# A change to a kernel

A Trainium2 kernel in raw Bass. Each change is traced through the code before it is run; then its result is given, and at the end why.

## The inputs

From the reference program:

~~~python
D_MODEL = 1024
BATCH = 1
SEQ = 512
DEPTH = 2
GRID_W = 64
CTX_LEN = 256
ROPE_THETA = 10000.0
EPS = 1e-6
NEG_INF = -1e30
Q_BLOCK = 128
D_FF = 4 * D_MODEL
MLA_HEADS = 8
MLA_NOPE = 64
MLA_ROPE = 32
MLA_V = 64
MLA_Q_RANK = 256
MLA_KV_RANK = 128
MLA_SCALE = (MLA_NOPE + MLA_ROPE) ** -0.5
DIFF_HEADS = 4
DIFF_HD = 64
DIFF_SCALE = DIFF_HD ** -0.5
GQA_HEADS = 8
GQA_KV_HEADS = 2
GQA_GROUP = GQA_HEADS // GQA_KV_HEADS
GQA_HD = 64
NA_HEADS = 8
NA_HD = 64
NA_WIN_ROWS = 8
NA_WIN_COLS = 16
NA_COL_CHUNK = 16
NA_COL_BAND = NA_COL_CHUNK + NA_WIN_COLS
HEAD_SCALE = GQA_HD ** -0.5
EVEN_SPLITS = (MLA_Q_RANK, MLA_KV_RANK, MLA_ROPE,
               DIFF_HEADS * 2 * DIFF_HD, DIFF_HEADS * 2 * DIFF_HD, DIFF_HEADS * 2 * DIFF_HD)
EVEN_IN = sum(EVEN_SPLITS)
EVEN_MIX = MLA_HEADS * MLA_V + DIFF_HEADS * 2 * DIFF_HD
ODD_IN = sum(ODD_SPLITS)
ODD_MIX = GQA_HEADS * GQA_HD + NA_HEADS * NA_HD
kernel_name = 'hybrid_flow_backbone'
_drawn_inputs = setup_inputs
def setup_inputs(seed: int = 0) -> dict:
    key = jax.random.key(seed)
    ks = jax.random.split(key, 22)
    n_even, n_odd = (DEPTH + 1) // 2, DEPTH // 2
    f32 = jnp.float32
    nrm = lambda k, shape: jax.random.normal(k, shape, f32)
    lin = lambda k, shape, fan_in: nrm(k, shape) * fan_in ** -0.5
    gain = lambda k, shape: 1.0 + 0.02 * nrm(k, shape)
    return {
        'x': nrm(ks[0], (BATCH, SEQ, D_MODEL)),
        'c': nrm(ks[1], (BATCH, D_MODEL)),
        'ctx': nrm(ks[2], (BATCH, CTX_LEN, D_MODEL)),
        'c_ctx': nrm(ks[3], (D_MODEL,)),
        'w_ada': lin(ks[4], (DEPTH, D_MODEL, 6 * D_MODEL), D_MODEL),
        'b_ada': 0.01 * nrm(ks[5], (DEPTH, 6 * D_MODEL)),
        'norm_g': gain(ks[6], (DEPTH, 4, D_MODEL)),
        'w_ff1': lin(ks[7], (DEPTH, D_MODEL, D_FF), D_MODEL),
        'w_ff2': lin(ks[8], (DEPTH, D_FF, D_MODEL), D_FF),
        'w_in_even': lin(ks[9], (n_even, D_MODEL, EVEN_IN), D_MODEL),
        'w_out_even': lin(ks[10], (n_even, EVEN_MIX, D_MODEL), EVEN_MIX),
        'mla_q_norm': gain(ks[11], (n_even, MLA_Q_RANK)),
        'mla_w_uq': lin(ks[12], (n_even, MLA_Q_RANK, MLA_HEADS * (MLA_NOPE + MLA_ROPE)), MLA_Q_RANK),
        'mla_kv_norm': gain(ks[13], (n_even, MLA_KV_RANK)),
        'mla_w_ukv': lin(ks[14], (n_even, MLA_KV_RANK, MLA_HEADS * (MLA_NOPE + MLA_V)), MLA_KV_RANK),
        'diff_lambda': 0.1 * nrm(ks[15], (n_even, 4, DIFF_HD)),
        'diff_subln': gain(ks[16], (n_even, 2 * DIFF_HD)),
        'w_in_odd': lin(ks[17], (n_odd, D_MODEL, ODD_IN), D_MODEL),
        'w_out_odd': lin(ks[18], (n_odd, ODD_MIX, D_MODEL), ODD_MIX),
        'gqa_qk_norm': gain(ks[19], (n_odd, 2, GQA_HD)),
        'na_rpb': 0.1 * nrm(ks[20], (n_odd, NA_HEADS, 2 * NA_WIN_ROWS - 1, 2 * NA_WIN_COLS - 1)),
    }
def setup_inputs(seed=0):
    import zlib
    import numpy as np
    out = dict(_drawn_inputs(seed))
    spreads = {}
    factors = {'b_ada': 2.724,
     'mla_q_norm': 8.0,
     'mla_kv_norm': 8.0,
     'diff_subln': 18.868,
     'gqa_qk_norm': 8.0,
     'na_rpb': 8.0}
    for name, (base, spread) in spreads.items():
        noise = np.random.default_rng([zlib.crc32(name.encode()), seed]).standard_normal(out[name].shape)
        drawn = base * np.exp(spread * noise) if base else spread * noise
        out[name] = __import__('jax').numpy.asarray(drawn.astype(out[name].dtype))
    for name, factor in factors.items():
        out[name] = (out[name] * factor).astype(out[name].dtype)
    return out
~~~

## The kernel

This version passes the check below. Parts that the changes do not touch are left out, as marked.

~~~python
from contextlib import ExitStack
import numpy as np
import concourse.bass as bass
from concourse import mybir
F32 = mybir.dt.float32
F32R = mybir.dt.float32r
BF16 = mybir.dt.bfloat16
I32 = mybir.dt.int32
ALU = mybir.AluOpType
ACT = mybir.ActivationFunctionType
AX = mybir.AxisListType
P = 128
D = 1024
KT = D // P
SEQ, CTX = 512, 256
TOK = SEQ + CTX
NT, NTL = TOK // P, SEQ // P
DFF = 4 * D
# ... lines 19 to 22 left out
RSTD_GAIN = D ** 0.5 * ROOT_LEAD
# ... lines 24 to 40 left out
K_ID, K_ONE, K_SEL, K_END = 0, 128, 256, 258
# ... lines 42 to 49 left out
def even_jobs():
    at = {}
    for n, i in enumerate((6, 8, 10, 12)):
        at[i] = ("qr", n // 2, n % 2)
    for p in range(4):
        first = N_DIFF + 2 * NT * (p - 1)
        for n, i in enumerate((0, 2, 4, 6) if p else (2, 4, 6, 8)):
            at[first + i] = (("pq", "pk")[n % 2], p, n // 2)
    for n, i in enumerate((57, 59, 61, 63, 65, 67, 69, 71)):
        at[i] = ("dif", n % 4, n // 4)
    return at
def build(nc, x, ctx, cols, rows, consts, tables, na_bias, w_ada, w_ada_t, w_ff1, w_ff2, w_in_even,
# ... lines 62 to 89 left out
    with ExitStack() as stack:
        sem = lambda name: stack.enter_context(nc.semaphore(name))
        at = [1152]
        def place(name, shape, dt, offset=None):
            size = int(np.prod(shape[1:])) * (2 if dt == BF16 else 4)
            if offset is None:
                offset = at[0]
                at[0] += (size + 31) // 32 * 32
            return nc.alloc_sbuf_tensor_at(name, shape, dt, offset=offset)
# ... lines 99 to 102 left out
        H = at[0]
        h = place("h", [P, NT, D], F32)
        dq2 = place("dq2", [P, 8, TOK], F32R, H)
        A = at[0]
        ahi = place("ahi", [P, KT, TOK], F32R)
        alo = place("alo", [P, KT, TOK], F32R)
        B = at[0]
        xn = place("xn", [P, NT, D], F32)
        C = at[0]
        at[0] += 48 * KB
        first_raw = [place(f"first_raw{i}", [P, KT, UW], F32, where)
                     for i, where in enumerate([C, C + 8 * KB, C + 16 * KB, C + 32 * KB, B, B + 8 * KB, B + 16 * KB])]
# ... lines 115 to 123 left out
        cqT = place("cqT", [P, 2, TOK], F32, B)
        ckvT = place("ckvT", [P, TOK], F32, B + 6 * KB)
        stage = place("stage", [P, 2, NT, UW], F32, B + 12 * KB)
        vmla = place("vmla", [P, NT, 512], F32, B + 12 * KB)
# ... lines 128 to 135 left out
        gkhi = place("gkhi", [P, 2, TOK], F32R, B)
        gklo = place("gklo", [P, 2, TOK], F32R, B + 6 * KB)
# ... lines 138 to 151 left out
        na_lo = place("na_lo", [P, 4, SEQ], F32R, B + 16 * KB)
        G = at[0]
        gate = place("gate", [P, 2, D], F32)
        silu_rows = place("silu_rows", [P, 2, D], F32, G)
        silu_diag = place("silu_diag", [P, 4, 4, P], F32, C + 24 * KB)
        gate_first = place("gate_first", [P, 2, D], F32, A + 28 * KB)
        S2 = at[0]
        at[0] += 12 * KB
# ... lines 160 to 165 left out
        junk = place("junk", [P, D], BF16, S2 + 8 * KB)
# ... lines 167 to 170 left out
        K3 = at[0]
        krs = place("krs", [64, TOK], F32R)
        gated_last = place("gated_last", [P, D], F32, S2)
        ada_junk = place("ada_junk", [P, D], BF16, K3)
        ada_junk0 = place("ada_junk0", [P, D], BF16, C + 46 * KB)
        lam_prod = place("lam_prod", [P, P], F32, at[0] - 3 * KB)
        cross_at = {"t1": C + 12 * KB, "t2": C + 24 * KB, "t3": C + 36 * KB, "t4": C}
        cross_hi = {t: place(f"{t}_hi", [P, 4, HALF], F32R, at_) for t, at_ in cross_at.items()}
        cross_lo = {t: place(f"{t}_lo", [P, 4, HALF], F32R, at_ + 6 * KB) for t, at_ in cross_at.items()}
        cross_first = {t: place(f"{t}_first", [P, 4, HALF], F32, at_) for t, at_ in cross_at.items()}
        cross_sum = {t: place(f"{t}_sum", [P, 4, HALF], F32, at_ + 6 * KB) for t, at_ in cross_at.items()}
        up_sum = [place("up_sum0", [P, 4, UW], F32, B), place("up_sum1", [P, 4, UW], F32, B + 4 * KB)]
        snap = [place("snap0", [P, 2, HALF], F32, B + 16 * KB), place("snap1", [P, 2, HALF], F32, B + 19 * KB)]
        hs = place("hs", [P, 4, TOK], F32, S2)
        s3_block = place("s3_block", [P, 2, HALF], F32, H + 12 * KB)
        s2_block = place("s2_block", [P, 2, HALF], F32, H + 15 * KB)
        mod_raw = [place(f"mod_raw{i}", [P, 2, D], F32, where)
                   for i, where in enumerate((A + 12 * KB, A + 20 * KB, B + 8 * KB, A + 30 * KB, H))]
        mod_raw += [place(f"mod_raw{5 + i}", [P, D], F32, where) for i, where in enumerate((C + 24 * KB, C + 28 * KB, B + 8 * KB, S2, S2 + 4 * KB))]
        down_at = (1152, C + 16 * KB, C + 32 * KB, C)
        down_land = [[place(f"down_land{q}{u}", [P, 4, 512], F32, down_at[q] + 8 * u * KB) for u in range(2)] for q in range(4)]
        tok_hi = [place(f"tok_hi{i}", [P, 2, HALF], F32R, A + 6 * i * KB) for i in range(4)]
        tok_lo = [place(f"tok_lo{i}", [P, 2, HALF], F32R, A + (6 * i + 3) * KB) for i in range(4)]
        tok_in = [place(f"tok_in{i}", [P, 2, HALF], F32, where)
                  for i, where in enumerate((H + 18 * KB, H + 21 * KB, A + 24 * KB, A + 27 * KB))]
        gate01 = place("gate01", [P, 2, D], F32, C + 24 * KB)
        in_hi0 = place("in_hi0", [P, KT, UW], F32R, C + 40 * KB)
        in_lo0 = place("in_lo0", [P, KT, UW], F32R, C + 8 * KB)
        token_rows = nc.dram_tensor("token_rows", (FF_CHUNKS, 7, P, 2, HALF), F32, kind="Internal").ap()
        gate_rows = nc.dram_tensor("gate_rows", (4, KT, 2, P), F32, kind="Internal").ap()
        h_rows = nc.dram_tensor("h_rows", (P, NT, D), F32, kind="Internal").ap()
        token_hi = [ahi[:, 2 * j:2 * j + 2, SEQ:TOK] for j in range(4)]
        token_lo = [alo[:, 2 * j:2 * j + 2, SEQ:TOK] for j in range(4)]
        for j in range(3):
            token_hi.append(place(f"token_hi{j}", [P, 2, UW], F32R, C + (32 + 4 * j) * KB)[:, :, :])
            token_lo.append(place(f"token_lo{j}", [P, 2, UW], F32R, C + (34 + 4 * j) * KB)[:, :, :])
        ring_hi = [place(f"ring_hi{j}", [P, 2, 512], F32R, C + 8 * j * KB) for j in range(4)]
        ring_lo = [place(f"ring_lo{j}", [P, 2, 512], F32R, C + (8 * j + 4) * KB) for j in range(4)]
        weight_sum = [place("weight_sum0", [P, 2, 512], F32, G + 4 * KB), place("weight_sum1", [P, 2, 512], F32, C + 44 * KB)]
        relu1 = place("relu1", [P, 2, SEQ], F32, S2)
        hid = place("hid", [P, 4, SEQ], F32, S2 + 4 * KB)
        token_sum = place("token_sum", [P, 2, UW], F32, K3)
        acc1 = place("acc1", [P, 2, 512], F32, B + 16 * KB)
        acc6 = place("acc6", [P, 2, 512], F32, B + 20 * KB)
        acc7 = place("acc7", [P, 2, 512], F32, H + 16 * KB)
        kons = place("kons", [P, K_END], F32)
        tabs = place("tabs", [P, NTL, T_END], F32)
        colv = place("colv", [P, C_END], F32)
        rowv = place("rowv", [P, 384], F32)
        mods = place("mods", [P, 96, 2], F32)
        scl = place("scl", [P, 2, 2, KT, 2], F32)
        gcol = place("gcol", [P, 2, 2, KT, 2], F32)
        silu = place("silu", [P, KT, 2], F32)
        silu32 = place("silu32", [P, KT, 32], F32, C + 45 * KB)
        sexp = place("sexp", [P, 2 * KT], F32)
        subc = place("subc", [P, 1], F32)
        lamt = place("lamt", [P, 2], F32)
        neglam = place("neglam", [P, 1], F32)
        ss = place("ss", [P, 24], F32)
        parts_ss = place("parts_ss", [P, NT, 4], F32)
        chv = place("chv", [P, 24], F32)
        norm_rstd = place("norm_rstd", [P, 16], F32)
        cha = place("cha", [P, 24], F32)
        chy = place("chy", [P, 24], F32)
        rstd = place("rstd", [P, 24], F32)
        token = place("token", [P, 1], F32)
        nmax = place("nmax", [P, 4], F32)
        rsum = place("rsum", [P, 4], F32)
        rinv = place("rinv", [P, 4], F32)
        ratio = place("ratio", [P, 4], F32)
        diff_rinv = place("diff_rinv", [P, 2 * N_DIFF], F32, C + 47 * KB)
        nmax1, rsum1, rinv1 = chv, cha, chy
        assert at[0] <= 229344, at[0]
        ident = kons[:, K_ID:K_ID + P]
        ones = kons[:, K_ONE:K_ONE + P]
        group_sum = kons[:, K_SEL:K_SEL + 2]
        ps = stack.enter_context(nc.psum_tensor("ps", [P, 8 * 512], F32))
        bank = lambda b, n=512, rows=P: ps[0:rows, 512 * b:512 * b + n]
        s_raw = [sem("raw_loaded0"), sem("raw_loaded1")]
        s_first = [sem(f"first_raw_loaded{i}") for i in range(8)]
        s_small = sem("columns_loaded")
        s_kons = sem("constants_loaded")
# ... lines 253 to 328 left out
        s_mod = sem("mods_ready")
# ... lines 330 to 370 left out
        streams = {0: (0, 1), 1: (0,)}
# ... lines 372 to 378 left out
        norm_groups("pre10", NTL)
# ... lines 380 to 383 left out
        for k in range(KT):
            group(("pre10", k, 1))
        for u in range(len(ODD_KINDS)):
            for fs in inproj1[u]:
                group(("in1", u) + fs)
        norm_groups("pre11", NT)
        def stage_slot(layer, u):
            return (0 if u == 4 else u) % 2
        def is_split_group(name):
            return (name[0] == "in0" and (2 <= name[1] < 6 or name[1:3] == (1, 1))
                    or name[0] == "in1" and ODD_KINDS[name[1]] in ("gq", "gkv"))
        def copied_by_scalar(n):
            name = tg_list[n]
            if name[0] in ("pre01", "pre10", "pre11"):
                if name[0] in ("pre01", "pre11") and name[2] == 1:
                    return name[1] % 4 < 2
                return name[1] % 4 != 3 or name[0] == "pre10" and name[2] == 1
            return n % 2 == 0 and not is_split_group(name)
        def wait_group_copied(eng, n):
            if n < 0:
                return
            mine = copied_by_scalar(n)
            eng.wait_ge(s_tga if mine else s_tgd, sum(copied_by_scalar(i) == mine for i in range(n + 1)))
        def wait_groups_before(eng, n):
            for mine in (True, False):
                last = [i for i in range(n) if copied_by_scalar(i) == mine]
                if last:
                    wait_group_copied(eng, last[-1])
        def span(s):
            return slice(0, SEQ) if s == 0 else slice(SEQ, TOK)
        def tiles(s):
            return range(0, NTL) if s == 0 else range(NTL, NT)
        def last_halves(nt):
            return [(0, 0), (1, 0), (0, 1), (1, 1)] + [(t, half) for t in range(2, nt) for half in range(2)]
        def norm_tiles(tag, s):
            return range(2 * s, 2 * s + 2) if tag == "pre11" else tiles(s)
        def norm_rows(tag, t):
            if tag == "pre00":
                return h[:, t, :]
            return xn[:, t - NTL if tag == "pre10" and t >= NTL else t, :]
        def norm_span(tag, s):
            return slice(UW * s, UW * s + UW) if tag == "pre11" else span(s)
        W_IN0, W_OUT0, W_FF0 = 0, 8, 12
        W_IN1 = W_FF0 + 2
        W_OUT1 = W_IN1 + 9
        W_FF1 = W_OUT1 + 4
        G_IN0 = 0
        G_QR = G_IN0 + 8 * NT
        G_V = G_QR + NT
        G_OUT0 = G_V + NT
        G_IN1 = G_OUT0 + 2 * NT
        turned_two_later = {3: 0, 4: 1, 6: 4}
        turned_spans = {"nq": [slice(0, SEQ)], "nk": [slice(0, TOK // 2), slice(TOK // 2, TOK)]}
        in1_tiles = [0, NTL, 2, 2, NT, 4, 4, 0, NT]
        G_OUT1 = G_IN1 + sum(in1_tiles)
        G_END = G_OUT1 + 2 * NTL
        S_DIFF = 2 * N_DIFF
        S_TOTAL = S_DIFF + N_EVEN - N_DIFF
        V_TOTAL = N_DIFF + (N_EVEN - N_DIFF) // 2
        raw_of_unit = [r for r, l in enumerate(loads) if l[0] in ("s", "ff")]
        raw_of_ada = [r for r, l in enumerate(loads) if l[0] == "ada"]
        raw_of_adat = [r for r, l in enumerate(loads) if l[0] == "adat"]
        R_OUT0 = raw_of_unit[W_OUT0]
        bias_raw = [r for r, l in enumerate(loads) if l[0] == "bias"]
        job_count = 0
        job_index = {}
        for i in sorted(jobs):
            job_index[jobs[i]] = job_count
            job_count += 1
        def pre_squares_after(post, t, j):
            return {("post00", 2, 1): (0, 1), ("post00", 3, 1): (2, 3),
                    ("post10", 1, 1): (0, 1)}.get((post, t, j), ())
        sq_index = {}
        sq_list = ([("pre00", t) for t in range(NT)] + [("cq", t) for t in range(NT)]
                   + [("ckv", t) for t in range(NT)] + [("diffnorm", i) for i in range(24)])
        next_norm = {"post00": "pre01", "post01": "pre10", "post10": "pre11", "post11": None}
        for post, nt in (("post00", NT), ("post01", NT), ("post10", NTL), ("post11", NTL)):
# ... lines 461 to 478 left out
        NORM_READY = {"pre00": 0, "pre01": 3, "pre10": 6, "pre11": 9}
# ... lines 480 to 482 left out
        XN = {"pre00": 0, "pre01": 6, "pre10": 12, "pre11": 18}
        RES = {"00": 0, "01": 6, "10": 12, "11": 16}
        TS = {"pre00": 0, "pre01": 16, "pre10": 32, "pre11": 48}
        PRODUCTS_END = {"pre01": G_IN1, "pre11": G_END}
        POST = {"in0": 0, "qr": 6, "in1": 7}
        GATE_WRITTEN = {"post00": 16, "post01": 80, "post10": 80, "post11": 144}
        GATE_MOVED = {"post00": 48, "post01": 112, "post10": 128, "post11": 160}
# ... lines 490 to 524 left out
        def both_tiles(name, c):
            b = 512 * part_bank(name, c)
            return ps[:, b:b + 1024].rearrange("p (m n) -> p m n", m=2)[:, :, 0:HALF]
# ... lines 528 to 591 left out
        def down_product(i):
            b = 512 * down_bank(i)
            return ps[:, b:b + 3 * 512].rearrange("p (t n) -> p t n", t=3)
# ... lines 595 to 636 left out
        def product_sum(i):
            return {1: acc1[:, :, :], 2: xn[:, 0:2, 0:512], 3: xn[:, 0:2, 512:D], 4: xn[:, 2:4, 0:512],
                    5: xn[:, 2:4, 512:D], 6: acc6[:, :, :], 7: acc7[:, :, :]}[i]
# ... lines 640 to 714 left out
        def _(sp):
# ... lines 716 to 957 left out
            def modulation_half(k):
                if k < 3:
                    sp.wait_ge(s_res, RES["01"] + NT)
                    sp.wait_ge(s_tg, tg_index["pre10", KT - 1, 0] + 1)
# ... lines 962 to 965 left out
                src = w_ada_t[mod_units[MOD_DOWN + k // 2] - ADA_FIRST][:, D * (k % 2):D * (k % 2) + D]
# ... lines 967 to 1010 left out
            straight(R_OUT0, loads_ff0)
            ff_in_phases()
            input_loads()
            straight(loads_in1 + len(ODD_KINDS), loads_ff1)
            ff_by_blocks(loads_ff1, W_FF1)
            for t in range(NTL):
                sp.wait_ge(s_res, RES["11"] + t + 1)
                sp.dma_start(out[0, P * t:P * t + P, :], h[:, t, :]).then_inc(s_out, 16)
            sp.wait_ge(s_out, 16 * NTL)
        def wait_raw(eng, r):
            if r < 8:
                eng.wait_ge(s_first[r], 16)
            else:
                eng.wait_ge(s_raw[r % 2], 16 * (r // 2 - 3))
        def raw_slot(r):
            return first_raw[r % 7] if r < 8 else raw[r % 2]
        @block.tensor
        def _(pe):
            def transposes(name, parts):
                wait_group_copied(pe, tg_index[name] - 4)
                for col, rows_, src in parts:
                    b = 512 * group_bank(name)
                    last = pe.transpose(ps[0:rows_, b + col:b + col + P], src, ident)
                last.then_inc(s_tg, 1)
            def norm_transposes(tag, k, s):
                name = (tag, k, s)
                n = tg_index[name]
                pe.wait_ge(s_xn, XN[tag] + norm_tiles(tag, s)[-1] + 1)
                early = TURNED_EARLY.get(tag, 0)
                if s == 0 and k < early:
                    wait_groups_before(pe, tg_index[tag, 0, 0])
                elif tag in PRODUCTS_END and s == 0 and k < early + 4:
                    pe.wait_ge(s_gf, PRODUCTS_END[tag] - 3 + k - early)
                else:
                    wait_group_copied(pe, n - 4)
                b = 512 * group_bank(name)
                for i, t in enumerate(norm_tiles(tag, s)):
                    last = pe.transpose(ps[:, b + P * i:b + P * i + P], norm_rows(tag, t)[:, P * k:P * k + P], ident)
                last.then_inc(s_tg, 1)
            def norm_phase(tag, product, context=True):
                def step(k, s):
                    wait_split_activations(tag, k, s)
                    product(k, s)
                early = TURNED_EARLY.get(tag, 0)
                behind = 3 if early else 4
                for k in range(early, KT):
                    norm_transposes(tag, k, 0)
                    if k >= behind:
                        step(k - behind, 0)
                for k in range(KT - behind, 7 if context else KT):
                    step(k, 0)
                if not context:
                    return
                for k in range(KT):
                    norm_transposes(tag, k, 1)
                    if k == 1:
                        step(7, 0)
                    if k >= 4:
                        step(k - 4, 1)
                for k in range(4, KT):
                    step(k, 1)
            def wait_weights(w, k):
                if w in QUARTERED and k < 6:
                    pe.wait_ge(s_lo_part, 3 * QUARTERED[w] + k // 2 + 1)
                else:
                    pe.wait_ge(s_lo, w + 1)
            def normed(part, k, a):
                return (ahi, alo)[part][:, k, a]
            def first_products(w, g0, act, nt, order=range(KT)):
                def product(k, s):
                    wait_weights(w, k)
                    if w == W_IN1 and k == 0 and s == 0:
                        pe.wait_ge(s_dadd, len(DOWN_ADDS))
                    for t in tiles(s):
                        if t >= nt:
# ... lines 1086 to 1153 left out
            def side_job(job):
# ... lines 1155 to 1157 left out
                if kind == "qr":
                    pe.wait_ge(s_post, POST["qr"] + 1)
                    for i, tile_ in enumerate(tiles(t)):
                        last = pe.transpose(bank(7)[:, P * i:P * i + P], qstage[:, tile_, P * a:P * a + P], ident)
                elif kind == "dif":
                    pe.wait_ge(s_dn, tiles(t)[-1] + 1)
                    for i, tile_ in enumerate(tiles(t)):
                        last = pe.transpose(bank(7)[:, P * i:P * i + P], odiff[:, tile_, P * a:P * a + P], ident)
# ... lines 1166 to 1174 left out
            def even_attention(tail):
                def scores(i, part):
# ... lines 1177 to 1197 left out
                    for a, b in even_keys(t):
                        for n, (q, keys) in enumerate(passes[part]):
                            last = pe.matmul(ps[:, c0:c0 + b - a], q, keys[:, a:b], start=(n == 0),
# ... lines 1201 to 1203 left out
                def probs_t(i):
# ... lines 1205 to 1210 left out
                    for k in range(n + other):
                        dst = bank(4)[:, P * k:P * k + P] if k < n else bank(5)[:, P * (k - n):P * (k - n) + P]
                        last = pe.transpose(dst, src[:, P * k:P * k + P], ident)
# ... lines 1214 to 1256 left out
            def odd_attention(tail):
                def scores(i):
# ... lines 1259 to 1263 left out
                    if kind == "gqa":
                        for a, b in ((0, SEQ), (SEQ, TOK)):
                            for keys in (gkhi, gklo):
                                last = pe.matmul(ps[:, b0 + a:b0 + b], gq2[:, 2 * p + m, tcol], keys[:, p // 2, a:b],
                                                 start=keys is gkhi, stop=keys is gklo)
                    else:
                        kb = BAND_START[t]
                        for part in range(2):
                            for m_ in range(2):
# ... lines 1273 to 1276 left out
                                last = pe.matmul(ps[:, col:col + UW], nq[rows_, p, tcol], keys, start=True, stop=True)
                    last.then_inc(s_s1, 1)
                def probs_t(i):
# ... lines 1280 to 1284 left out
                    for b in range(2):
                        src, c0, n = (parts[0], 384 * b, 3) if len(parts) == 1 else (parts[b], 0, 4)
                        for k in range(n):
                            last = pe.transpose(bank(4 + b)[:, P * k:P * k + P], src[:, c0 + P * k:c0 + P * k + P], ident)
                    last.then_inc(s_t1, 1)
                def values(v):
# ... lines 1291 to 1302 left out
                    for k in range(n):
                        for m in range(2):
# ... lines 1305 to 1313 left out
                            last = pe.matmul(ps[rows_, b0:b0 + P], val, mov, start=(k == 0), stop=(k == n - 1))
# ... lines 1315 to 1351 left out
            def first_hidden(layer, w):
                tag = f"pre{layer}1"
                def product(k, s):
# ... lines 1355 to 1357 left out
                    for mt in range(2):
                        c0 = 512 * (4 + 2 * mt) + a.start
                        last = three_pass(ps[:, c0:c0 + a.stop - a.start],
# ... lines 1361 to 1525 left out
            def modulation_rows(j):
# ... lines 1527 to 1531 left out
                for k in range(KT):
                    rows_ = slice(32 * (k % 4), 32 * (k % 4) + 32)
                    last = pe.matmul(ps[rows_, b:b + UW], silu32[:, k, :], raw_slot(r)[:, k, :],
# ... lines 1535 to 1542 left out
            def turn_first(k, s):
# ... lines 1544 to 1547 left out
                for i, t in enumerate(tiles(s)):
                    last = pe.transpose(ps[:, b + P * i:b + P * i + P], h[:, t, P * k:P * k + P], ident)
# ... lines 1550 to 1597 left out
            def turned_products(w, g, spans, behind=()):
                for f in range(2):
# ... lines 1600 to 1608 left out
                    for k in behind[4 * f:4 * f + 4]:
                        norm_transposes("pre10", k, 1)
            def input_projection(layer, w0, g):
                n_units = 8 if layer == 0 else 9
                for u in range(n_units):
                    w = w0 + u
                    nt = NT if layer == 0 else in1_tiles[u]
                    if u == 0:
                        opening() if layer == 0 else norm_phase("pre10", wide_first(w, g, normed, NTL, range(KT)), False)
# ... lines 1618 to 1629 left out
                    if (layer, u) == (1, 4):
                        wait_split_activations("pre10", KT - 1, 1)
# ... lines 1632 to 1675 left out
            even_attention({N_EVEN + 1 + j: early_product(4 + j) for j in range(3)})
# ... lines 1677 to 1767 left out
        def _(act):
# ... lines 1769 to 1809 left out
            def normalize(pre, ready, tiles_):
                act.wait_ge(s_rstd, NORM_READY[pre] + ready)
                for t in tiles_:
                    act.activation(norm_rows(pre, t), h[:, t, :], ACT.Copy,
                                   scale=norm_rstd[:, 8 + t:9 + t]).then_inc(s_xn, 1)
            def norm_entry(pre, w, extra, last=None):
# ... lines 1816 to 1825 left out
                if pre != "pre10":
# ... lines 1827 to 1868 left out
            def gate_write(i, layer, sub):
                act.dma_start(gate_rows[i].rearrange("k s p -> p (k s)"), gcol[:, layer, sub, :, :].rearrange("p k s -> p (k s)"),
                              allow_slow_non_contiguous=True).then_inc(s_grow, 16)
            def gate_read(post, i, dst, streams_):
                act.wait_ge(s_grow, GATE_WRITTEN[post])
                for s in streams_:
                    act.dma_start(dst[:, s, :].rearrange("p (k n) -> p k n", n=P),
                                  gate_rows[i, :, s, :].partition_broadcast(P)).then_inc(s_grow, 16)
# ... lines 1877 to 1911 left out
            def split_groups(tag, s, at_step=None):
                early = TURNED_EARLY.get(tag, 0) if s == 0 else 0
                for k in range(early, KT + 1):
                    if k == 1 and s == 0:
                        group_hi(tag, 0, s)
                    if k < KT and copied_by_scalar(tg_index[tag, k, s]):
                        if k + KT * s >= 4:
                            act.wait_ge(s_tlo, TS[tag] + KT * s + max(k - 3, 0 if s == 0 or tag == "pre10" else -9))
# ... lines 1920 to 1924 left out
            def context_slices(slices):
                a = norm_span("pre10", 1)
                for k in slices:
                    n = tg_index["pre10", k, 1]
                    act.wait_ge(s_tlo, TS["pre10"] + KT + max(k - 3, 0))
                    copy_group(("pre10", k, 1))
# ... lines 1931 to 1952 left out
            def input_projection(layer, w0, g):
                n_units = 8 if layer == 0 else 9
                groups_of = inproj0 if layer == 0 else inproj1
                for u in range(n_units):
# ... lines 1957 to 2010 left out
                    if (layer, u) == (1, 1):
                        normalize("pre10", 3, (4, 5))
# ... lines 2013 to 2016 left out
                    turned = turned_two_later.get(u, -1) if layer == 1 else u - 1
                    if turned >= 0:
                        for fs in groups_of[turned]:
                            copy_group((f"in{layer}", turned) + fs)
            def even_attention():
                def probs_b(i):
                    act.wait_ge(s_t, i + 1)
                    if i >= 4:
                        act.wait_ge(s_pv, even_value_of(i - 4) + 1)
                    n, other = even_split(i)
                    act.activation(pT[:, i % 4, P * n:P * (n + other)], bank(5, P * other), ACT.Copy).then_inc(s_ptb, 1)
                def exponentials(i, part):
                    width = P * len(even_ktiles(evens[i][2]))
                    freed = (i - 2 if i < N_DIFF else max(N_DIFF, i - 3)) if i < N_DIFF or i >= N_DIFF + 2 else 0
                    if part >= len(even_probs(i)):
                        return
                    s = first_score(i) + part
                    act.wait_ge(s_mx, s + 1)
                    if part == 0 and freed > 0:
                        act.wait_ge(s_t, freed)
                    act.activation(even_probs(i)[part][:, 0:width], ps[:, 1024 * (s % 2):1024 * (s % 2) + width], ACT.Exp,
                                   bias=nmax[:, s % 4:s % 4 + 1], scale=1.0,
                                   accum_out=rsum[:, s % 4:s % 4 + 1]).then_inc(s_ex, 1)
                def diff_squares(i):
                    _, hd, t, _ = evens[i]
                    act.wait_ge(s_oe, i + 1)
                    square_sum(("diffnorm", i), odiff[:, t, P * hd:P * hd + P], 4 * t + hd, ada_junk0)
                def output_hi(i):
                    _, p, t, _ = evens[i]
                    v = even_value_of(i)
                    act.wait_ge(s_pv, v + 1)
                    act.activation(mla_hi[:, p, P * t:P * t + P], bank(6, P), ACT.Copy).then_inc(s_oh, 1)
                def latent_values(t):
                    g = G_V + t
                    act.wait_ge(s_g, g + 1)
                    act.activation(vmla[:, t, :], bank(6 + g % 2), ACT.Copy).then_inc(s_gf, 1)
                for i in range(N_EVEN + 5):
                    if i - 1 in jobs:
                        side_copy(jobs[i - 1])
                    if N_DIFF <= i < N_EVEN + 3:
                        probs_b(i - 3)
                    if i < N_EVEN:
                        exponentials(i, 0)
                    if 3 <= i < N_DIFF:
                        probs_b(i - 3)
                    if i < N_EVEN:
                        exponentials(i, 1)
                    if i < 3:
                        latent_values(2 * i)
                        latent_values(2 * i + 1)
                    if N_DIFF + 1 <= i < 2 * N_DIFF + 1:
                        diff_squares(i - N_DIFF - 1)
                    if N_DIFF + 4 <= i < N_EVEN + 4 and i % 2 == 1:
                        output_hi(i - 4)
                    if i == N_EVEN - 8:
                        split_hi_quarter(W_OUT0, 0)
                    if i == N_EVEN - 7:
                        split_hi_quarter(W_OUT0, 1)
                        split_hi_quarter(W_OUT0, 2)
                    if i == N_EVEN - 5:
                        split_hi_quarter(W_OUT0, 3)
            def odd_attention():
                def probs_b(i):
                    act.wait_ge(s_t1, i + 1)
                    if odd_values_before_copy(i):
                        act.wait_ge(s_v1, odd_values_before_copy(i))
                    n = 384 if rounds[i][0] == "gqa" else 512
                    act.activation(odd_probs_t(i)[:, n:2 * n], bank(5, n), ACT.Copy).then_inc(s_cb1, 1)
                def exponentials(i):
                    act.wait_ge(s_m1, i + 1)
                    if odd_transposes_before_exp(i):
                        act.wait_ge(s_t1, odd_transposes_before_exp(i))
                    parts = odd_probs(i)
                    n = parts[0].shape[1]
                    for m, dst in enumerate(parts):
                        c = 2 * (i % 4) + m
                        b0 = 1024 * (i % 2) + 512 * m
                        last = act.activation(dst, ps[:, b0:b0 + n], ACT.Exp, bias=nmax1[:, c:c + 1], scale=1.0,
# ... lines 2095 to 2109 left out
                    if i in (N_GQA, N_GQA + 1):
                        probs_b(i - 2)
                    exponentials(i)
                    if i == 1:
                        last_value_tile()
                    if 4 <= i and (i - 4 >= N_GQA or i % 2 == 1):
                        output_hi(odd_value_of(i - 4))
                    if i >= N_ODD - 3:
                        split_hi_quarter(W_OUT1, i - N_ODD + 3)
                last = N_ODD - 1
                probs_b(last - 3)
                output_hi(odd_value_of(last - 4))
                split_hi_quarter(W_OUT1, 2)
                probs_b(last - 2)
                exponentials(last)
                output_hi(odd_value_of(last - 3))
                probs_b(last - 1)
                split_hi_quarter(W_OUT1, 3)
                output_hi(odd_value_of(last - 2))
                probs_b(last)
                output_hi(odd_value_of(last - 1))
                output_hi(odd_value_of(last))
            def output_projection(layer, w0, g0):
                nt = NT if layer == 0 else NTL
                def products(tiles_):
                    for t in tiles_:
                        g = g0 + t
                        act.wait_ge(s_g, g + 1)
                        act.activation(xn[:, t, 0:512], bank(g % 4), ACT.Copy).then_inc(s_gf, 1)
                def squares(tiles_):
                    for t in tiles_:
                        act.wait_ge(s_gf, g0 + t + 1)
                        post_square(f"post{layer}0", t, 0, xn[:, t, 0:512])
                split_hi(w0 + 1)
                act.wait_ge(s_mod, 1 if layer == 0 else 3)
                if layer == 0:
                    gate_write(0, 0, 0)
                    products(range(NTL))
                    act.wait_ge(s_s, S_TOTAL)
                    gate_read("post00", 0, gate_first, streams[0])
                    squares(range(NTL))
                    split_hi(w0 + 2)
                    products(range(NTL, NT))
                else:
                    gate_read("post10", 2, gate, streams[1])
                    split_hi(w0 + 2)
                    products(range(NTL))
                for j in range(4):
                    split_hi_quarter(w0 + 3, j)
                squares(range(NTL, NT) if layer == 0 else range(NTL))
                out_boundary(layer, g0 + nt)
            def ff_in_phases():
                def hidden(m):
                    act.wait_ge(s_f1, m + 1)
                    b = 512 * (4 + 2 * (m % 2))
                    dst, src = hs[:, m, :], ps[:, b:b + TOK]
                    if m >= 2:
                        dst = dst.rearrange("p (s n) -> p s n", s=2)
                        src = ps[:, b:b + 1024].rearrange("p (s n) -> p s n", s=2)[:, :, 0:HALF]
                    act.activation(dst, src, ACT.Relu).then_inc(s_relu, 1)
                    act.wait_ge(s_relu, m + 1)
                    act.activation(hs[:, m, :], hs[:, m, :], ACT.Square).then_inc(s_rsq, 1)
                def part_hi(name, c):
                    n = part_number(name, c)
                    if name in SUM_OF_PART:
                        act.wait_ge(s_bsum, sum_count(c, SUM_OF_PART[name]))
                    else:
                        r = block_raw(c, 1 if name == "p4" else 0)
                        act.wait_ge(s_raw[r % 2], raw_value(r))
                    if n < 4:
                        act.wait_ge(s_f1, 2 if n < 2 else 4)
                    else:
                        act.wait_ge(s_block, 2 * (n - 4) + 2)
                    act.activation(part_slot(n)[0], part_source(name), ACT.Copy).then_inc(s_part_hi, 1)
                def halves_hi(t):
                    act.wait_ge(s_cross, 4 if t == "t4" else 3)
                    act.activation(cross_hi[t][:, :, :], cross_sum[t][:, :, :], ACT.Copy).then_inc(s_cross_hi, 1)
                def snapshot(c, name):
# ... lines 2188 to 2263 left out
                for m in range(2, 56):
# ... lines 2265 to 2268 left out
                    if m == 42:
                        act.wait_ge(s_mod, 2)
                        gate_write(1, 0, 1)
                        gate_write(2, 1, 0)
                    elif m == 48:
                        act.wait_ge(s_dlo, down_number("p7", 5) + 1)
                        gate_read("post01", 1, gate01, streams[0])
# ... lines 2276 to 2288 left out
                normalize("pre10", 1, (0, 1))
# ... lines 2290 to 2294 left out
                norm_entry("pre10", W_IN1, {1: [quarter(1)], 3: [quarter(2)], 4: [last_tiles], 5: [quarter(3)],
                                            6: [second(0)], 7: [second(1)], 8: [second(2), second(3)]})
            def ff_by_blocks():
# ... lines 2298 to 2332 left out
                for c in range(-1, 7):
                    if c == 3:
                        act.wait_ge(s_res, RES["10"] + NTL)
                        gate_write(3, 1, 1)
                    elif c == 4:
                        gate_read("post11", 3, gate, streams[1])
# ... lines 2339 to 2406 left out
            even_attention()
# ... lines 2408 to 2457 left out
        def _(dve):
# ... lines 2459 to 2504 left out
            def post_root(post, t0, n):
# ... lines 2506 to 2508 left out
                link(dve.scalar_tensor_tensor(out=v, in0=parts[:, :, 0], scalar=D * EPS, in1=parts[:, :, 1],
                                              op0=ALU.add, op1=ALU.add))
                link(inverse_root(t0, n, norm_rstd))
            def pre_root(pre, t0, n=2):
                c = slice(8 + t0, 8 + t0 + n)
                dve.wait_ge(s_sq, sq_index[pre, t0 + n - 1] + 1)
                link(dve.tensor_scalar(chv[:, c], ss[:, c], D * EPS, None, ALU.add))
# ... lines 2516 to 2562 left out
            def split_groups(tag, s, at_step=None):
                early = TURNED_EARLY.get(tag, 0) if s == 0 else 0
                for k in range(early, KT + 2):
                    if k < KT and not copied_by_scalar(tg_index[tag, k, s]):
                        if k + KT * s >= 4:
                            dve.wait_ge(s_tlo, TS[tag] + KT * s + max(k - 3, 0 if s == 0 or tag == "pre10" else -9))
# ... lines 2569 to 2573 left out
            def gate_of(post, t):
                rows_ = {"post00": gate_first, "post01": gate01}.get(post, gate)
# ... lines 2576 to 2587 left out
            def gate_product(post, t, g):
                dve.wait_ge(s_sq, sq_index[post, t, 1] + 1)
                dve.wait_ge(s_gf, g)
                dve.tensor_tensor(xn[:, t, 512:D], bank(g % 4), gate_of(post, t)[:, 512:D], ALU.mult).then_inc(s_gf, 1)
            def residual(post, t, src=None, halves=1):
                n = D // halves
# ... lines 2594 to 2599 left out
            def norm_entry(pre, w, extra):
# ... lines 2601 to 2610 left out
                if pre != "pre10":
# ... lines 2612 to 2742 left out
            def stage_ready():
                dve.tensor_copy(token[:, :], ident[:, 0:1]).then_inc(s_post, 1)
# ... lines 2745 to 2766 left out
            def process_odd(u):
# ... lines 2768 to 2770 left out
                if kind == "gq":
                    dve.wait_ge(s_tlo, TS["pre10"] + KT * (u + 1))
# ... lines 2773 to 2823 left out
            def input_projection(layer, w0):
                n_units = 8 if layer == 0 else 9
                groups_of = inproj0 if layer == 0 else inproj1
                for u in range(n_units):
# ... lines 2828 to 2832 left out
                    if (layer, u) == (1, 2):
                        split_groups("pre10", 1, lambda k: split_lo(w0 + 4) if k == 5 else None)
# ... lines 2835 to 2854 left out
                if layer == 1:
# ... lines 2856 to 2858 left out
                    gate_columns(1, 1).then_inc(s_mod, 1)
                    dve.wait_ge(s_mod, 3)
# ... lines 2861 to 2882 left out
            def even_attention():
                def maximum(i, part):
# ... lines 2885 to 2889 left out
                    dve.tensor_reduce(nmax[:, s % 4:s % 4 + 1], ps[:, 1024 * (s % 2):1024 * (s % 2) + width], AX.X,
# ... lines 2891 to 2959 left out
            def odd_attention():
                def maxima(i):
# ... lines 2962 to 2965 left out
                    if kind == "gqa":
                        dve.tensor_reduce(nmax1[:, c:c + 1], ps[:, b0:b0 + TOK], AX.X, ALU.max,
# ... lines 2968 to 2972 left out
                    both = ps[:, b0:b0 + 1024].rearrange("p (m n) -> p m n", m=2)
# ... lines 2974 to 3038 left out
            def ff_in_phases():
# ... lines 3040 to 3199 left out
                for m in range(2, 56):
# ... lines 3201 to 3227 left out
                    elif m == 39:
# ... lines 3229 to 3232 left out
                        gate_columns(0, 1).then_inc(s_mod, 1)
# ... lines 3234 to 3247 left out
                post, pre = "post01", "pre10"
# ... lines 3249 to 3270 left out
                for t in (4, 5):
                    gate_columns_of(post, t, 0, D, 0)
# ... lines 3273 to 3278 left out
            def ff_by_blocks():
# ... lines 3280 to 3334 left out
                def take(c, j):
                    g = F2_LAST + 14 * c + 2 * j
                    dve.wait_ge(s_f2, g + 2)
                    src = ps[:, 512 * (g % 4):512 * (g % 4) + 1024].rearrange("p (t n) -> p t n", t=2)
# ... lines 3339 to 3423 left out
            for i in range(4):
                col = silu[:, 4 * (i % 2):4 * (i % 2) + 4, i // 2]
                dve.tensor_tensor(silu_diag[:, i, :, :], ident.unsqueeze(1).broadcast_to([P, 4, P]),
# ... lines 3427 to 3462 left out
                dve.wait_ge(s_thi, TS["pre00"] + KT * s + k + 1)
                dve.tensor_tensor(alo[:, k, a], tmp[:, n % 4, 0:a.stop - a.start],
                                  ahi[:, k, a].bitcast(F32), ALU.subtract).then_inc(s_tlo, 1)
            def opening():
                pre_root("pre00", 0)
                pre_root("pre00", 2)
                spread_rows(0)
                spread_rows(1)
                spread_rows(2)
                first_mods(0)
                spread_rows(3)
                split_lo(W_IN0)
                for j in range(1, KT):
                    if j == KT - 1:
                        split_lo_part(W_IN0 + 1, 0)
                        split_lo_part(W_IN0 + 1, 1)
                    first_lo(j - 1, 0)
                    first_mods(j)
                    first_copy(j, 0)
                    if j == 5:
                        pre_root("pre00", 4)
                split_lo_part(W_IN0 + 1, 2)
                first_lo(KT - 1, 0)
                split_lo_part(W_IN0 + 1, 3)
                for k in range(KT + 1):
                    if k < KT:
                        first_copy(k, 1)
                    if k:
                        first_lo(k - 1, 1)
            opening()
            lambda_sums()
            dve.wait_ge(s_srow, 4)
            input_projection(0, W_IN0)
            for t in range(NTL - 1):
                dve.wait_ge(s_gf, G_QR + t + 1)
                mla_rope(qstage[:, t, :], t, MLA_H)
            lambda_column()
            even_attention()
            def later_modulation():
                dve.wait_ge(s_ada, 4 * ADA_EARLY)
                modulation(16, 40)
                link(scale_columns(0, 1))
                gate_columns(0, 0).then_inc(s_mod, 1)
                dve.wait_ge(s_mod, 1)
            later_modulation()
            output_projection(0, W_OUT0, G_OUT0)
            ff_in_phases()
            input_projection(1, W_IN1)
            odd_attention()
            output_projection(1, W_OUT1, G_OUT1)
            ff_by_blocks()
def shape_tables():
    t = np.arange(SEQ)
    row, col = (t // GRID_W).astype(np.float32), (t % GRID_W).astype(np.float32)
    parts = []
    for rot in (64, 32):
        n = rot // 4
        inv = (np.float32(10000.0) ** (-np.arange(n, dtype=np.float32) / np.float32(n))).astype(np.float32)
        ang = np.concatenate([row[:, None] * inv, col[:, None] * inv], axis=-1).astype(np.float32)
        parts += [np.cos(ang), -np.sin(ang), np.sin(ang)]
    return np.concatenate(parts, axis=-1).astype(np.float32)
def spread_bias(rpb):
    q, k = np.arange(P), np.arange(UW)
    r, c = q // CC, q % CC
    i, kc = k // BAND, k % BAND
    out = np.full((CHUNKS, P, 8, UW), -1e30, dtype=rpb.dtype)
    for j in range(CHUNKS):
        qcol = CC * j + c
        kcol = BAND_START[j] + kc
        start = np.clip(qcol - 8, 0, GRID_W - 16)
        seen = (kcol[None, :] >= start[:, None]) & (kcol[None, :] < start[:, None] + 16)
        rows_ = np.broadcast_to(i[None, :] - r[:, None] + 7, seen.shape)
        cols_ = np.clip(kcol[None, :] - qcol[:, None] + 15, 0, 30)
        for hd in range(8):
            out[j, :, hd, :][seen] = rpb[hd][rows_, cols_][seen]
    return out
def column_units(w, starts):
    rows = w.reshape(KT, P, w.shape[1])
    return np.stack([np.moveaxis(rows[:, :, c:c + UW], 0, 1).reshape(P, UE) for c in starts])
def wide_units(w, halves):
    rows = w.reshape(2, 4, P, w.shape[1])
    return np.stack([np.moveaxis(rows[kh][:, :, 512 * n:512 * n + 512], 0, 1).reshape(P, UE)
# ... lines 3545 to 3548 left out
def kernel(**inputs):
# ... lines 3550 to 3564 left out
    ada_rows = np.stack([a["w_ada"][u // 24][:, UW * (u % 24):UW * (u % 24) + UW].T.reshape(2, P, D).transpose(1, 0, 2)
                         .reshape(P, 2 * D) for u in range(ADA_FIRST, 48)])
    first_ada = a["w_ada"][0][:, :2 * D].reshape(D, 2, KT, P).transpose(0, 2, 1, 3).reshape(D, 2 * D)
# ... lines 3568 to 3584 left out
    args.append(nc.dram_tensor("out_h", (1, SEQ, D), F32, kind="ExternalOutput").ap())
    build(nc, *args)
    return run(nc, [feeds], core_ids=[0]).results[0]["out_h"]
~~~

## The check

Each version is built for the chip and then run in the instruction-level simulator with its race detector on. The run must end, and the outputs must be finite and agree with the reference within bounds. A version can fail by a data race, a semaphore race, a deadlock, NaN or inf, wrong values, a read of memory that it has not written, or a refusal by the build. The simulator fills memory that was never written with NaN and refuses most reads of bytes that still belong to an earlier tile.

## Change 1, to the kernel above

~~~diff
--- before.py
+++ after.py
@@ -213,7 +213,10 @@
         acc1 = place("acc1", [P, 2, 512], F32, B + 16 * KB)
         acc6 = place("acc6", [P, 2, 512], F32, B + 20 * KB)
         acc7 = place("acc7", [P, 2, 512], F32, H + 16 * KB)
+        KONS = at[0]
         kons = place("kons", [P, K_END], F32)
+        ident_r = place("ident_r", [P, P], F32R, KONS)[:, :]
+        xn_turned = place("xn_turned", [P, NT, D], F32R, B)
         tabs = place("tabs", [P, NTL, T_END], F32)
         colv = place("colv", [P, C_END], F32)
         rowv = place("rowv", [P, 384], F32)
@@ -421,6 +424,8 @@
             if tag == "pre00":
                 return h[:, t, :]
             return xn[:, t - NTL if tag == "pre10" and t >= NTL else t, :]
+        def turned_rows(tag, t):
+            return xn_turned[:, t - NTL if tag == "pre10" and t >= NTL else t, :]
         def norm_span(tag, s):
             return slice(UW * s, UW * s + UW) if tag == "pre11" else span(s)
         W_IN0, W_OUT0, W_FF0 = 0, 8, 12
@@ -1045,7 +1050,7 @@
                     wait_group_copied(pe, n - 4)
                 b = 512 * group_bank(name)
                 for i, t in enumerate(norm_tiles(tag, s)):
-                    last = pe.transpose(ps[:, b + P * i:b + P * i + P], norm_rows(tag, t)[:, P * k:P * k + P], ident)
+                    last = pe.transpose(ps[:, b + P * i:b + P * i + P].bitcast(F32R), turned_rows(tag, t)[:, P * k:P * k + P], ident_r)
                 last.then_inc(s_tg, 1)
             def norm_phase(tag, product, context=True):
                 def step(k, s):
~~~

### Trace

1. The hunks, in order.
 - Allocation: `KONS = at[0]` is saved before `kons`. `ident_r`, [128,128] F32R, is placed at KONS, and `xn_turned`, [P, NT, D] F32R, at B.
 - Helper: `turned_rows` indexes `xn_turned` with the tile arithmetic of `norm_rows`.
 - `norm_transposes`: the PE transpose takes F32R rows, the F32R identity, and a PSUM output bitcast to F32R. No semaphore or bank number changes.

2. Does the allocation move anything? `place` advances `at[0]` only when `offset is None`. Both new names pass an offset, so growth is zero bytes and the 229344 assertion sees the old total. `KONS` is read before `kons` advances it, so the two share a start.

3. Does `ident_r` cover the identity? `K_ID` is 0, and `ident = kons[:, K_ID:K_ID + P]` is columns 0 to 127, bytes 0 to 511 of each row from KONS. `ident_r` is 128 four-byte elements there. The same 512 bytes match. The new name itself has no writer; the bytes arrive through `kons`. The load and the PE's wait on `s_kons` are left out, but `turn_first` already transposes `h` with `ident` on the same engine in the opening, and no wait is removed.

4. Does `xn_turned` name the same rows? `xn` takes B when `B = at[0]`; its shape is 128 x 6 x 1024 with four-byte elements, 24 KiB per partition. `xn_turned` has the same shape and element size.
 - pre01, t=0: index 0; t=5: index 5.
 - pre10, t=3: index 3; t=4 and 5: indices 0 and 1, as in `norm_rows`.
 - pre11, s=1: tiles 2 and 3.
 - pre00 would name `xn` instead of `h`, but the printed opening transpose, `turn_first`, reads `h` directly, and the other printed uses carry pre10 or a `norm_phase` tag. The lines of `opening` on the PE are left out.

5. Who writes those bytes first? In the printed lines, ScalarE: `act.activation(norm_rows(pre, t), h[:, t, :], ACT.Copy, ...).then_inc(s_xn, 1)`. The PE waits `XN[tag] + norm_tiles(tag, s)[-1] + 1`: pre01 s=0 gives 6+3+1=10, s=1 gives 12; pre10 s=0 gives 16, s=1 gives 18; pre11 s=0 gives 20, s=1 gives 22. The increment rides on the activation, which the Trainium skill's PSUM page gives as a completion signal. The wait covers the last tile in each case, so the bytes are written under every count.

6. Can a later overwrite race with the new reads? Slots 0 and 1 are rewritten for pre10 tiles 4 and 5 by `normalize("pre10", 3, (4, 5))`. The reads keep their place, count and `last.then_inc(s_tg, 1)`, so whatever ordered the old reads orders these byte ranges. Only the duration of a transpose can change, and all consumers wait by semaphore. This closes for ordering.

7. Is the output legal? Destinations are `b + P*i` with i up to 3: 128*4 = 512 columns, one 2 KiB bank. The PSUM page says a transpose writes its input dtype uncast, so F32R input calls for an F32R output, which `.bitcast(F32R)` supplies. Elements remain four bytes; the pairing hazard of 1- or 2-byte transposes does not apply. The transposes of one group write disjoint columns of the bank.

8. Do values survive? The consumers split what comes of the transposed value into hi and lo halves, so a rounding to F32R here would lose precision. The identity's 0 and 1 are exact. By the page's "uncast" rule, the transpose moves bits, so the F32 contents written by `normalize` reach PSUM whole and the F32 readers of `ps` see them. A rounding simulator would give small errors; the skill does not describe one for transposes.

9. Might the build object that F32 data feed an F32R operand? The kernel elsewhere writes F32R tiles before using them as matmul operands, `ahi` for example. Here the producer writes `xn` as F32 and only the alias is F32R. The Trainium skill does not say whether a producer's dtype is checked, nor whether a name with no writer is. This is the one point no printed line closes. The alias gives the PE operands of a single declared dtype, with matching identity and output.

10. Weighing: space, addresses, indices, waits and bank bounds all close. The riskiest access is the F32R read of `xn_turned`, closed for ordering by `pe.wait_ge(s_xn, ...)` and for values by the uncast transpose. The remaining risk is a build refusal over unrounded operands, then precision loss. The forecast is a pass, with moderate confidence.

Verdict before the run: it passes the check (chance of passing: 60 in 100).

### Result

The version read memory that it had not written, or went out of bounds.

~~~text
RuntimeError: Attempt to read data for sbuf tensor ident_r_206 (id: 163) accessed memory that's potentially conflicting with
  - kons_205 (line 98, 
~~~

## Trying a fix

The message says that a read through ident_r_206 (id 163) met bytes that belong to kons_205. The line 98 is kons's: the allocating return of `place`; the rest is cut. The change set it off with `ident_r = place("ident_r", ..., KONS)`, a second tensor over the first 512 bytes of each kons row. The constants are written under `kons`; no printed line writes `ident_r`, so steps 3 and 4 matched addresses but not ownership. At B too the names differ: `normalize` writes `xn`, while the transpose would read `xn_turned`. A repair can read each operand through the tensor that was written, only with another dtype. A bitcast of the slice does this, as `ahi[:, k, a].bitcast(F32)` does; copying into new tiles would need space and waits.

~~~diff
--- before.py
+++ after.py
@@ -214,8 +214,5 @@
         acc6 = place("acc6", [P, 2, 512], F32, B + 20 * KB)
         acc7 = place("acc7", [P, 2, 512], F32, H + 16 * KB)
-        KONS = at[0]
         kons = place("kons", [P, K_END], F32)
-        ident_r = place("ident_r", [P, P], F32R, KONS)[:, :]
-        xn_turned = place("xn_turned", [P, NT, D], F32R, B)
         tabs = place("tabs", [P, NTL, T_END], F32)
         colv = place("colv", [P, C_END], F32)
@@ -246,4 +243,5 @@
         assert at[0] <= 229344, at[0]
         ident = kons[:, K_ID:K_ID + P]
+        ident_r = ident.bitcast(F32R)
         ones = kons[:, K_ONE:K_ONE + P]
         group_sum = kons[:, K_SEL:K_SEL + 2]
@@ -425,6 +423,4 @@
                 return h[:, t, :]
             return xn[:, t - NTL if tag == "pre10" and t >= NTL else t, :]
-        def turned_rows(tag, t):
-            return xn_turned[:, t - NTL if tag == "pre10" and t >= NTL else t, :]
         def norm_span(tag, s):
             return slice(UW * s, UW * s + UW) if tag == "pre11" else span(s)
@@ -1051,5 +1047,5 @@
                 b = 512 * group_bank(name)
                 for i, t in enumerate(norm_tiles(tag, s)):
-                    last = pe.transpose(ps[:, b + P * i:b + P * i + P].bitcast(F32R), turned_rows(tag, t)[:, P * k:P * k + P], ident_r)
+                    last = pe.transpose(ps[:, b + P * i:b + P * i + P].bitcast(F32R), norm_rows(tag, t)[:, P * k:P * k + P].bitcast(F32R), ident_r)
                 last.then_inc(s_tg, 1)
             def norm_phase(tag, product, context=True):
~~~

Both operands now name the tensors that were written, `kons` and `xn`, so the ownership refusal should go. Space, addresses, waits and the F32R transpose stay as they were. The bitcasts tie F32 producers to F32R operands, which a build check on rounding could refuse where the unwritten aliases had hidden it. Rounding of the rows would lose precision. Neither is shown by the message, so a pass is somewhat more likely than not. Chance of passing: 62 in 100.

The patched version was refused by the build.

~~~text
DOES NOT COMPILE: [INTERNAL_ERROR] [NCC_INLA001] Unhandled exception with message: === BIR verification failed ===
Reason: Instruction output is consumed by FP32r matmult I-4583 but is not rounded to FP32r
Instruction: I-235
Opcode: DMACopy
Instruction Source: (DMACopy: I-235)Source Kernel "kernel:"File "kernel.py",line 718
Output index: 0
Argument AP:
Access Pattern: [[258,128],[1,258]]
Offset: 0
Memory Location: {kons_205}@SB<0,221312>(128x1032)#Internal DebugInfo: <kons_205||[128, 258]>
[cut]
~~~

### A second try, on top of the first

The first fault gave way to one it hid: the unwritten aliases had no producer, while the bitcasts show F32 ones. The build refuses I-4583, an FP32r matmult, because DMACopy I-235 fills kons_205 unrounded (line 718; row 258 elements, 1032 bytes). The `xn` rows repeat it: `normalize` writes F32, then step 8's bit-exact claim cannot be used. One cure is to give both operands producers with F32R output. `norm_rows` can return an F32R tile at B, so ScalarE's `normalize` and the transpose share it. The identity needs an engine copy: 512 bytes at `K3 + 2 * KB`, where `ada_junk`, `lam_prod` and `token_sum` end sooner and only `krs` reaches. After DVE's even attention its reads have likely ended. A semaphore must order the copy before the PE.

~~~diff
--- before.py
+++ after.py
@@ -243,5 +243,6 @@
         assert at[0] <= 229344, at[0]
         ident = kons[:, K_ID:K_ID + P]
-        ident_r = ident.bitcast(F32R)
+        ident_r = place("ident_r", [P, P], F32R, K3 + 2 * KB)
+        xn_turned = place("xn_turned", [P, NT, D], F32R, B)
         ones = kons[:, K_ONE:K_ONE + P]
         group_sum = kons[:, K_SEL:K_SEL + 2]
@@ -329,4 +330,5 @@
         s_gated = sem("output_gated")
         s_mod = sem("mods_ready")
+        s_ident = sem("identity_rounded")
         s_mods0 = sem("first_mods_ready")
         s_silu = sem("silu_ready")
@@ -422,5 +424,5 @@
             if tag == "pre00":
                 return h[:, t, :]
-            return xn[:, t - NTL if tag == "pre10" and t >= NTL else t, :]
+            return xn_turned[:, t - NTL if tag == "pre10" and t >= NTL else t, :]
         def norm_span(tag, s):
             return slice(UW * s, UW * s + UW) if tag == "pre11" else span(s)
@@ -1037,4 +1039,5 @@
                 name = (tag, k, s)
                 n = tg_index[name]
+                pe.wait_ge(s_ident, 1)
                 pe.wait_ge(s_xn, XN[tag] + norm_tiles(tag, s)[-1] + 1)
                 early = TURNED_EARLY.get(tag, 0)
@@ -1047,5 +1050,5 @@
                 b = 512 * group_bank(name)
                 for i, t in enumerate(norm_tiles(tag, s)):
-                    last = pe.transpose(ps[:, b + P * i:b + P * i + P].bitcast(F32R), norm_rows(tag, t)[:, P * k:P * k + P].bitcast(F32R), ident_r)
+                    last = pe.transpose(ps[:, b + P * i:b + P * i + P].bitcast(F32R), norm_rows(tag, t)[:, P * k:P * k + P], ident_r[:, :])
                 last.then_inc(s_tg, 1)
             def norm_phase(tag, product, context=True):
@@ -3507,4 +3510,5 @@
                 dve.wait_ge(s_mod, 1)
             later_modulation()
+            dve.tensor_copy(ident_r[:, :], ident).then_inc(s_ident, 1)
             output_projection(0, W_OUT0, G_OUT0)
             ff_in_phases()
~~~

Both F32R operands now have engine writers with F32R output, so the refusal should go; no space is added, and one count orders the identity copy. The cost is precision: the rows that ScalarE's `normalize` writes are rounded before the hi and lo split, and the bounds may be tighter than that. Left-out readers of `xn` or of the `krs` bytes are a smaller risk. A failure on values is about as likely as a pass. Chance of passing: 42 in 100.

The patched version passed the check.

The pass shows that the build, race detector and bounds accept F32R operands with F32R producers; it was not run on a chip. The patch cures both faults, but gives up exact rows: those that ScalarE's `normalize` writes are rounded before the hi and lo split. No hunk was tested alone. The end of the `krs` reads was guessed at, since those lines are left out. `norm_rows` still returns F32 `h` for pre00, to mend if a `norm_transposes` call takes that tag.

## Why change 1 failed

Two rules decide the case: the first stopped change 1 in its run, and the second stopped the first try in its build. The first comes from the check's text: most reads of bytes that still belong to an earlier tensor are refused under another name, even at the right address. For that fault only the checker objects: address, bytes and `pe.wait_ge(s_xn, ...)` are the same under either name.

The second comes from the build's message in the first try: the build refuses an FP32r matmult when an instruction such as this DMACopy writes the tensor it reads without rounding to FP32r, and a transpose counts as such a matmult. A bitcast renames the dtype and rounds nothing. The PSUM page of the Trainium skill says that a transpose writes its input dtype uncast, which settles the output and not the producers.

Before the change both rules were kept: `norm_transposes` read `norm_rows(...)` and `ident` through the tensors that had been written, as F32, so no operand of it had to be rounded.

The trace in hindsight. Step 3 went wrong. It wrote "The new name itself has no writer; the bytes arrive through `kons`", which is the first fault, and closed on matching bytes and the order of the load. It assumed that equal addresses suffice, though the check says that the simulator "refuses most reads of bytes that still belong to an earlier tile".

Step 5's counts for `xn_turned`, 10, 12, 16, 18, 20 and 22, are right, but the writes go through `xn`.

Step 9 asked both deciding questions, the producer's dtype and the name without a writer, and left them open. The check's text answered the second; the first try's build answered the first. Its remark that `ahi` is written as F32R before use pointed the right way.

Step 8 relied on F32 contents passing whole, a form that the build refused once the bitcasts tied the operands to their F32 producers. Step 10 ranked a refusal over unrounded operands first among the remaining risks; that refusal came only in the first try, whose bitcasts tie the operands to their F32 producers. The fault that stopped change 1, the read of `ident_r`, it did not rank. The patched version passed with the rows of ScalarE's `normalize` rounded, so the precision loss from that rounding stayed within the bounds.

Step 6 holds for ordering: the unchanged wait and increment in the hunk support it.

To carry over. When a change places a second named tensor over live bytes in order to read them, look for a write through that new name before its first read; under this check, matching offsets and correct waits do not make most such reads legal. For an F32R matmult operand, look also at the producer's output dtype: a bitcast at the read does not round it.
